# A change to a kernel

A Trainium2 kernel in Tile. Each change is traced through the code before it is run; then its result is given, and at the end why.

## The inputs

From the reference program:

~~~python
D_MODEL = 1024
BATCH = 1
SEQ = 256
DEPTH = 2
EXPAND = 2
D_INNER = EXPAND * D_MODEL
N_MEM = 256
EPS = 1e-6
NEG = -1e30
BIG = 1e30
POOL_WINDOWS = (2, 4, 8, 16)
POOL_WIDTH = 3 * D_INNER // 8
POOL_GROUP = POOL_WIDTH // len(POOL_WINDOWS)
RET_HEADS = 4
RET_DK = 128
RET_DV = 192
RET_CHUNK = 128
ROPE_BASE = 10000.0
MEM_HEADS = 4
MEM_DH = 128
MEM_WIDTH = MEM_HEADS * MEM_DH
NSA_HEADS = 12
NSA_KV = 2
NSA_HPG = NSA_HEADS // NSA_KV
NSA_DH = 128
CMP_BLOCK = 32
CMP_STRIDE = 16
CMP_HIDDEN = 256
SLC_BLOCK = 64
SLC_TOPK = 8
WINDOW = 512
NSA_QBLOCK = 32
REL_BUCKETS = 32
REL_MAX_DIST = 128
EVEN_SPLITS = (POOL_WIDTH, RET_HEADS * RET_DK, RET_HEADS * RET_DK, RET_HEADS * RET_DV, MEM_WIDTH, D_INNER)
ODD_SPLITS = (NSA_HEADS * NSA_DH,) + (NSA_KV * NSA_DH,) * 6 + (3 * NSA_HEADS, MEM_WIDTH, D_INNER)
EVEN_COLS = sum(EVEN_SPLITS)
ODD_COLS = sum(ODD_SPLITS)
GRID_W = 64
NA_HEADS = 8
NA_HEAD_DIM = 64
NA_WIN_ROWS = 8
NA_WIN_COLS = 16
MLA_HEADS = 8
MLA_Q_RANK = 384
def setup_inputs(seed=0):
    out = dict(first_inputs(seed))
    for name, value in second_inputs(seed + 1).items():
        if name != "x":
            out[name + "_2"] = value
    return out
def setup_inputs(seed=0):
    import zlib
    import numpy as np
    out = dict(_drawn_inputs(seed))
    spreads = {}
    factors = {'mem_norm_g': 8.0,
     'od_cmp_pe': 3.039,
     'od_cmp_b1': 8.0,
     'norm_mix_2': 7.392,
     'na_rpb_2': 6.171,
     'mla_q_norm_2': 8.0,
     'mla_kv_norm_2': 8.0,
     'norm_moe_2': 3.784,
     'norm_ple_2': 178.154,
     'norm_final_2': 181.211}
    for name, (base, spread) in spreads.items():
        noise = np.random.default_rng([zlib.crc32(name.encode()), seed]).standard_normal(out[name].shape)
        drawn = base * np.exp(spread * noise) if base else spread * noise
        out[name] = __import__('jax').numpy.asarray(drawn.astype(out[name].dtype))
    for name, factor in factors.items():
        out[name] = (out[name] * factor).astype(out[name].dtype)
    return out
~~~

## The kernel

This version passes the check below. Parts that the changes do not touch are left out, as marked.

~~~python
import math
from contextlib import ExitStack, nullcontext
import numpy as np
import concourse.bass as bass
import concourse.tile as tile
from concourse import mybir
F32 = mybir.dt.float32
FR = mybir.dt.float32r
BF = mybir.dt.bfloat16
AF = mybir.ActivationFunctionType
OP = mybir.AluOpType
AX = mybir.AxisListType
P = 128
S = 256
D = 1024
# ... lines 16 to 18 left out
def fr(ap):
    return ap.bitcast(FR)
# ... lines 21 to 67 left out
class Chunks:
    def __init__(self, tiles):
        self.tiles = tiles
# ... lines 71 to 85 left out
    A, out = declare(nc)
# ... lines 87 to 105 left out
def build(tc, A, out, phases="ABCDEF", taps=None, log=None, order=None, plan=None):
    nc = tc.nc
    V, AC, G, T, SY = nc.vector, nc.scalar, nc.gpsimd, nc.tensor, nc.sync
    with ExitStack() as ctx:
        slots = ctx.enter_context(tc.tile_pool(name="slots", bufs=NS))
        cp = ctx.enter_context(tc.tile_pool(name="cp", bufs=1))
# ... lines 112 to 119 left out
        def bank(name="b", tag="d"):
            bufs = {"d": 3, "s": 2, "t": 2, "o": 1}[tag]
            return pp.tile([P, 512], F32, tag=tag, bufs=bufs, name=nm(name))
        def small(n, name="s"):
            for size, bufs in ((8, 24), (32, 8), (64, 3), (128, 3), (256, 3)):
                if n <= size:
                    return wp.tile([P, size], F32, tag=f"sm{size}", bufs=bufs, name=nm(name))[:, 0:n]
        def w2(name, tag):
            return wp.tile([P, 512], F32, tag=tag, bufs={"p": 2, "pt": 2, "g": 2}[tag], name=nm(name))
# ... lines 129 to 138 left out
        def free(n=1):
            live[0] -= n
            event(-n, 0)
# ... lines 142 to 148 left out
        def add_load(key, src, kc, n):
            assert kc * n <= 2048
            specs[key] = (src, kc, n)
        def issue():
            key = order[issued[0]]
            src, kc, n = specs[key]
# ... lines 155 to 158 left out
        def load_beside(key):
            src, kc, n = specs[key]
# ... lines 161 to 165 left out
        def get(key):
            if key in beside:
                return Chunks(beside[key])
            if log is not None and key not in ring:
                order.append(key)
            while key not in ring:
                issue()
            return ring[key]
        def done(key):
            if key in beside:
                return
            del ring[key]
            live[0] -= 1
            event(0, 1)
        def rows(ap, r0, n, c0, w):
            return ap[r0 : r0 + n, c0 : c0 + w].rearrange("(k p) n -> p k n", p=P)
# ... lines 182 to 187 left out
        xr = cp.tile([P, 2, D], F32, name="xr")
        for tt in range(2):
# ... lines 190 to 198 left out
        mhalf = cp.tile([P, 16], F32, name="mhalf")
# ... lines 200 to 203 left out
        rc16 = cpk[:, 385:481].rearrange("p (c t) -> p c t", c=6)
        gcol = cpk[:, 481:NCP]
        def gc(key, i):
            o = GOFF[key] + i
            return gcol[:, o : o + 1]
# ... lines 209 to 214 left out
        def rstd_rows(src2, pin=False):
            ss = small(2, "ss")
            j0 = w2("sq", "g").bitcast(BF)
            j1 = w2("sq", "g").bitcast(BF)
            a = AC.activation(j0, src2[0], AF.Square, accum_out=ss[:, 0:1])
            b = V.tensor_tensor_reduce(j1, src2[1], src2[1], 1.0, 0.0, OP.mult, OP.add, ss[:, 1:2])
            if pin:
                tc.keep_in_program_order(a)
                tc.keep_in_program_order(b)
            return rstd_of(ss, 2, D)
        sums = {}
        def half_squares(h, src=None, key="x"):
            if h == 0:
                sums[key] = small(4, "ss")
            for tt in range(2):
                x_ = xr[:, tt, 512 * h : 512 * h + 512] if src is None else src[tt]
                AC.activation(junk.bitcast(BF), x_, AF.Square, accum_out=sums[key][:, 2 * h + tt : 2 * h + tt + 1])
            if h == 0:
                V.tensor_scalar(sums[key][:, 0:2], sums[key][:, 0:2], 1.0 / D, EPS, op0=OP.mult, op1=OP.add)
        def mean_squares(key="x"):
            ss = sums.pop(key)
            m = small(2, "ms")
            V.scalar_tensor_tensor(m, ss[:, 2:4], 1.0 / D, ss[:, 0:2], op0=OP.mult, op1=OP.add)
# ... lines 238 to 244 stand in the diff
                half_squares(0)
# ... lines 246 to 251 stand in the diff
                    prep(k0)
                b = bank("tp", "t")
                for i in range(n2):
                    for tt in range(2):
                        T.transpose(
                            b[:, i * 256 + tt * 128 : i * 256 + tt * 128 + 128],
                            srcs[tt][:, (k0 + i) * 128 : (k0 + i + 1) * 128],
                            ident,
                        )
                for i in range(n2):
                    k = k0 + i
# ... lines 263 to 289 stand in the diff
                self.uh, self.ul = ch(s8(name + "h")), ch(s8(name + "l"))
                self.gain = lambda k: gc(gkey, gi * 8 + k)
                self.u = ([self.uh], [self.ul])
# ... lines 293 to 311 stand in the diff
            a, b = src.shape[1], src.shape[2]
            h, l = (
                hp.tile([P, 1024], F32, tag=t, name=nm(t))[:, : a * b].rearrange("p (a b) -> p a b", a=a)
                for t in ("wh", "wl")
            )
            with behind(0):
                AC.activation(fr(h), src, AF.Copy)
# ... lines 319 to 331 stand in the diff
            h, l = split(w)
            kc = w.shape[1]
            for k in range(kc):
# ... lines 335 to 338 left out
        def proj_b(keys, u, evac, ku=0, nt=None):
            ct = 0
            for key in keys:
                w = get(key)
                m = w.shape[2] // 128
                for c in range(0, m, 2):
                    mm = min(2, m - c)
                    b = bank("mb")
# ... lines 347 to 350 left out
                done(key)
        def mm_a_acc(banks, w, n, u, ku, first, last):
            kc = w.shape[1]
            step = 2 if n > 256 else 4
            for k0 in range(0, kc, step):
                ks = min(step, kc - k0)
                h, l = split(w[:, k0 : k0 + ks, :])
                for tt in range(2):
                    o = banks[tt][:, :n]
                    sl = slice(tt * 128, tt * 128 + 128)
# ... lines 361 to 379 left out
        def copy_b(dst, off=0, scale=None, eng="act"):
# ... lines 381 to 389 left out
        def copy_a(dst, eng="dve", r=None):
# ... lines 391 to 398 left out
        def softmax_rows(sc, p, nb=None):
            mn, sm, rc = small(1, "mn"), small(1, "sum"), small(1, "rc")
            if nb is None:
                V.tensor_reduce(mn, sc, axis=AX.X, op=OP.min)
                AC.activation(p, sc, AF.Exp, bias=mn, scale=-1.0, accum_out=sm)
            else:
                V.tensor_tensor_reduce(p, sc, nb, 1.0, 3e38, OP.add, OP.min, mn)
                AC.activation(p, p, AF.Exp, bias=mn, scale=-1.0, accum_out=sm)
            V.reciprocal(rc, sm)
            V.tensor_scalar(p, p, rc, None, op0=OP.mult)
            return p
# ... lines 410 to 435 left out
        class Gated:
            def __init__(self, name):
                self.raw = [ch(s8(name + "r0")), ch(s8(name + "r1"))]
                self.sg = [ch(s8(name + "g0")), ch(s8(name + "g1"))]
                self.name = name
                self.yh, self.yl = [None, None], [None, None]
            def outputs(self, half):
                self.yh[half] = ch(s8(f"{self.name}h{half}"))
                self.yl[half] = ch(s8(f"{self.name}l{half}"))
            def r(self, c, n=1):
                return self.raw[c // 8][:, c % 8 : c % 8 + n, :]
            def g(self, c, n=1):
                return self.sg[c // 8][:, c % 8 : c % 8 + n, :]
            def gate(self, key, c):
                def ev(ct, ps, m):
                    th = w2("th", "g").rearrange("p (m t) -> p m t", m=2)
                    AC.activation(th, ps, AF.Tanh, scale=0.5)
                    V.scalar_tensor_tensor(self.g(c, 2), th, 1.0, ps, op0=OP.add, op1=OP.mult)
                proj_b([key], self.u, ev)
            def finish(self, c):
                r, g = flat2(self.r(c, 2)), flat2(self.g(c, 2))
                V.scalar_tensor_tensor(g, r, 0.5, g, op0=OP.mult, op1=OP.mult)
                h, l = (flat2(t[c // 8][:, c % 8 : c % 8 + 2, :]) for t in (self.yh, self.yl))
                AC.activation(fr(h), g, AF.Copy)
# ... lines 460 to 478 stand in the diff
        EG = [8, 10, 12, 14, 6, 4, 0, 2]
        EK = [2, 3, 1, 0]
        OG = [12, 14, 0, 2, 4, 6, 8, 10]
        OK = [3, 0, 1, 2]
        def loads_A():
            W = A["ev_w_in"][0]
            load_b("rq", W, 768, 512)
            add_load("ret_tab", A["c_apack"].rearrange("p (a n) -> p a n", a=1), 1, 1536)
            load_b("rk", W, 1280, 512)
            load_b("za", W, 0, 768)
            add_load("mem", A["mem"][0].rearrange("(a p) d -> p a d", p=P), 2, 1024)
            load_a("rv0", W, 1792, 512)
            load_b("rv1", W, 2304, 256)
            add_load("pool_w", rows(A["ev_pool_w"][0].rearrange("g k n -> (g k) n"), 0, 768, 0, 192), 6, 192)
            load_b("mk0", A["ev_w_mem_kv"][0], 0, 512)
            load_a("mv0", A["ev_w_mem_kv"][0], 512, 512)
# ... lines 495 to 498 left out
            load_b("mk1", A["od_w_mem_kv"][0], 0, 512)
# ... lines 500 to 518 left out
        def loads_mix(i):
# ... lines 520 to 525 left out
            for hf in range(2):
                add_load(f"qu{i}.{hf}", rows(A["mla_wq_up_2"][i], 0, 384, 384 * hf, 384), 3, 384)
            for hf in range(2):
                add_load(f"kvu{i}.{hf}", rows(A["mla_wkv_up_2"][i], 0, 256, 512 * hf, 512), 2, 512)
            load_b(f"ga{i}", W, 2208, 1024)
            load_b(f"gb{i}", W, 3232, 1024)
            for hf in range(2):
                add_load(f"na{i}.{hf}", rows(A["w_na_o_2"][i], 0, 512, 512 * hf, 512), 4, 512)
            for hf in range(2):
                add_load(f"ml{i}.{hf}", rows(A["w_mla_o_2"][i], 0, 512, 512 * hf, 512), 4, 512)
            load_out(f"mo{i}", A["w_out_2"][i], [0, 1])
        def loads_moe(i):
            for e in range(16):
                for q in range(4):
# ... lines 540 to 546 stand in the diff
            for h in range(2):
                load_a(f"pg{i}{h}", A["ple_gate_w_2"][i], 512 * h, 512)
        for ph in phases:
            if ph == "A":
                loads_A()
            elif ph in "BD":
                loads_mix("BD".index(ph))
# ... lines 554 to 560 stand in the diff
            rv = s8("rv")[:, 0:1536].rearrange("p (a n) -> p a n", a=2)
            def rot_evac(dst, scale):
                def ev(ct, ps, m):
                    rot = get("ret_tab")[:, 0, 0:512].rearrange("p (a t) -> p a t", a=2)
                    for i in range(m):
                        src = ps[:, i, :]
                        d = dst[:, ct + i, :]
                        t1 = w2("r1", "p")
                        for a, b in ((0, 64), (64, 0)):
                            V.tensor_tensor(
                                t1[a : a + 64, 256:512], src[b : b + 64, :], rot[a : a + 64, 1, :], op=OP.mult
                            )
                        V.tensor_tensor(t1[:, 0:256], src, rot[:, 0, :], op=OP.mult)
                        G.tensor_tensor(d, t1[:, 0:256], t1[:, 256:512], op=OP.add)
                        if scale is not None:
                            G.tensor_scalar(d, d, scale, None, op0=OP.mult)
# ... lines 577 to 579 left out
            dec = get("ret_tab")[:, 0, 512:1536].rearrange("p (h t) -> p h t", h=4)
            zp = s8("zp")[:, 0:1632].rearrange("p (c t) -> p c t", c=6)
            sv = s8("sv")[:, 0:1632].rearrange("p (c t) -> p c t", c=6)
            sw = s8("sw")[:, 0:1632].rearrange("p (c t) -> p c t", c=6)
            pl = s8("pl")[:, 0:1536].rearrange("p (c t) -> p c t", c=6)
            for t in (zp, sv, sw):
                G.memset(t[:, :, 0:16], 0.0)
            def za_evac(ct, ps, m):
                AC.activation(zp[:, ct : ct + m, 16:272], ps, AF.Copy)
            proj_b(parts("za", 3), u, za_evac)
            pieces = {
# ... lines 591 to 595 left out
            src = zp
            for lv in range(4):
                dst = (sv, sw)[lv % 2]
                c_lo = (0, 1, 3, 4)[lv]
                d = 1 << lv
                G.tensor_tensor(
# ... lines 602 to 613 stand in the diff
                            1.0 / (2 << lv),
                            zp[p0:p1, c, 32:272],
# ... lines 616 to 622 stand in the diff
            mu = norm_T([me[:, 0, :], me[:, 1, :]], "mem_norm_g", 0, "memT", pin=True)
            done("mem")
            def mem_kv():
                t = s8("memkv")
# ... lines 627 to 629 left out
            def mem_v(l, mv):
                proj_a(parts(f"mv{l}", 2), mu, copy_a(lambda tt: mv[:, tt, :]))
            Y = Gated("ye")
            Y.u = u
            rt = s8("ro")[:, 0:1536].rearrange("p (a n) -> p a n", a=2)
            def retention(h):
                b = bank("att", "s")
                T.matmul(b[:, 0:256], kT[:, h, 0:128], qT[:, h, :], start=True, stop=True)
                T.matmul(b[:, 256:384], kT[:, h, 128:256], qT[:, h, 128:256], start=True, stop=True)
                at = w2("at", "p")
                V.tensor_tensor(at[:, 0:256], b[:, 0:256], dec[:, h, :], op=OP.mult)
                V.tensor_tensor(at[:, 256:384], b[:, 256:384], dec[:, h, 0:128], op=OP.mult)
                o = bank("ro", "o")
                vs_ = slice(h * 192, h * 192 + 192)
                T.matmul(o[:, 0:192], at[:, 0:128], rv[:, 0, vs_], start=True, stop=True)
                T.matmul(o[:, 256:448], at[:, 128:256], rv[:, 0, vs_], start=True, stop=False)
                T.matmul(o[:, 256:448], at[:, 256:384], rv[:, 1, vs_], start=False, stop=True)
                st = small(12, "st")
                mvr = small(4, "mvr")
                for tt in range(2):
                    V.bn_stats(st[:, 6 * tt : 6 * tt + 6], o[:, 256 * tt : 256 * tt + 192])
                    V.bn_aggr(mvr[:, 2 * tt : 2 * tt + 2], st[:, 6 * tt : 6 * tt + 6])
                ve, rs = small(2, "ve"), small(2, "rs")
# ... lines 653 to 659 stand in the diff
                        rs[:, tt : tt + 1],
# ... lines 661 to 666 stand in the diff
                pw = get("pool_w")
                for half in range(2):
                    c0 = 3 * half
                    bk = [bank("pl") for _ in range(3)]
# ... lines 671 to 675 left out
                    ):
                        for oc, o0, o1, n0 in outs:
                            for j, (p0, p1, c) in enumerate(ks):
                                T.matmul(
                                    bk[oc][o0:o1, 0:256],
                                    pw[p0:p1, c, n0 : n0 + (o1 - o0)],
                                    pl[p0:p1, c, :],
# ... lines 683 to 685 left out
                    for j in range(3):
                        AC.activation(flat2(Y.r(c0 + j)), bk[j][:, 0:256], AF.Copy, scale=gc("pool_scale", c0 + j))
                done("pool_w")
# ... lines 689 to 699 stand in the diff
            retention(3)
            mem_v(0, mv0)
            free(2)
            done("ret_tab")
            for c in range(0, 6, 2):
                b = bank("rT", "t")
# ... lines 706 to 712 left out
                V.tensor_copy(flat2(Y.r(6 + c, 2)) if c == 0 else flat2(Y.r(6 + c, 2)), b)
            free()
            pool_products()
            rb = small(12, "rb")
            G.dma_start(rb[0:32, :], A["rel_bias"])
            ohb = small(256, "ohb")
            G.dma_start(ohb[0:32, :], A["c_ohb"])
            fb = bank("fb", "t")
            T.matmul(fb[0:12, 0:256], rb[0:32, :], ohb[0:32, :], start=True, stop=True)
            fs = w2("fs", "p")
            G.memset(fs[0:12, 0:128], BIGM)
# ... lines 724 to 732 stand in the diff
            for n, c in enumerate(EG):
                if n >= 4:
                    Y.gate(f"eg{c}.0", c)
                    Y.finish(EG[n - 4])
            for c in EG[4:]:
                Y.finish(c)
            free(6)
            out_proj("eo", Y.y(), EK, half_squares)
            free(4)
            tap("h1")
            u = norm_T([xr[:, 0, :], xr[:, 1, :]], "norm_g", 1, "uT1", rstd_x())
            mk1, mv1 = mem_kv()
            mem_k(1, mk1, 0)
            mem_k(1, mk1, 1)
            mem_v(1, mv1)
            free(2)
# ... lines 749 to 773 left out
            for a in range(2):
                G.memset(flat[:, :, :, 15:16], 0.0)
                for v in range(2):
                    s_ = kcv[:, a, v, :]
                    src = bass.AP(s_.tensor, s_.offset, [list(s_.ap[0]), [1, 32], [16, 15]])
# ... lines 779 to 781 left out
                for q in range(4):
                    w = get(f"cw{a}{q}")
                    for jj in range(8):
                        j = q * 8 + jj
                        q4 = j % 4
                        T.matmul(
# ... lines 788 to 792 left out
                            tile_position=(0, 32 * q4),
# ... lines 794 to 808 left out
                hT = small(64, "hT")
# ... lines 810 to 848 left out
            gls = small(256, "gls")
            V.tensor_copy(gls[0:36, :], gb_[0:36, 0:256])
            gbt = bank("glT", "t")
            for tt in range(2):
                T.transpose(gbt[:, 36 * tt : 36 * tt + 36], gls[0:36, 128 * tt : 128 * tt + 128], ident[0:36, 0:36])
            for tt in range(2):
                AC.activation(glg[:, tt, :], gbt[:, 36 * tt : 36 * tt + 36], AF.Tanh, scale=0.5)
                V.tensor_scalar(glg[:, tt, :], glg[:, tt, :], 1.0, 0.5, op0=OP.add, op1=OP.mult)
            V.tensor_scalar(glg[:, 0, 0:12], glg[:, 0, 0:12], rowm, None, op0=OP.mult)
            Y = Gated("yo")
            Y.u = u
            og = list(OG)
            def gates(n):
                for _ in range(n):
                    c = og.pop(0)
# ... lines 864 to 870 stand in the diff
                b = bank("nc", "t")
                sc = b[:, 0:192].rearrange("p (a h n) -> p a h n", a=2, h=6)
                pc = pcs[:, 512 * g : 512 * g + 512].rearrange("p (a h n) -> p a h n", a=2, h=8)
                G.memset(pc, BIGM)
                for tt, (c0, n) in enumerate(((159, 7), (31, 15))):
                    for hh in range(6):
                        h = 6 * g + hh
                        lq = qa[h // 8][:, h % 8, tt * 128 : tt * 128 + 128]
# ... lines 879 to 883 left out
                mn, sm = small(12, "mnc"), small(12, "smc")
                mn, sm = (x.rearrange("p (a h) -> p a h", a=2) for x in (mn, sm))
                V.tensor_reduce(mn, v, axis=AX.X, op=OP.min)
                V.tensor_tensor(v, v, mn.unsqueeze(3).to_broadcast([P, 2, 6, 16]), op=OP.subtract)
                AC.activation(v, v, AF.Exp, scale=-1.0)
# ... lines 889 to 901 left out
            def nsa_head(h):
# ... lines 903 to 912 left out
                for tt in (1, 0):
# ... lines 914 to 930 left out
                    pb = bank("npT", "t")
# ... lines 932 to 934 left out
                    pt = w2("npt", "pt")
                    AC.activation(pt[:, 0 : 2 * n], pb[:, 0 : 2 * n], AF.Copy)
                    for j in range(nb):
                        br, st = (j // 2, j % 2) if tt else (j, 0)
                        T.matmul(
                            o[:, tt * 128 : tt * 128 + 128],
                            VV[:, st, br, g * 128 : g * 128 + 128],
                            pt[:, j * 128 : j * 128 + 128],
                            start=False,
                            stop=(tt == 0 and j == nb - 1),
                        )
                V.tensor_copy(flat2(Y.r(h)), o[:, 0:256])
            def oq(q):
# ... lines 948 to 958 stand in the diff
                oq(q + 3)
                nsa_head(2 * q + 1)
                if q < 2:
                    Y.finish(OG[q])
            cmp_probs(1)
            free(1)
            for q in range(3, 6):
# ... lines 966 to 968 left out
                if q == 4:
                    free(2)
                    Y.outputs(0)
                    Y.finish(OG[2])
                    gates(1)
                if q == 5:
                    Y.finish(OG[3])
                    Y.finish(OG[4])
            free(1)
            free(4)
# ... lines 979 to 986 left out
            raw = Raw("norm_mix", 0, "uTm")
            def after(h):
                sl = slice(512 * h, 512 * h + 512)
# ... lines 990 to 1009 left out
        def gain_rows(g_ap):
            gbc = s8("gbc")[:, 0:1024]
            G.dma_start(gbc, g_ap.partition_broadcast(P))
            return gbc
        def phase_mix(i):
# ... lines 1015 to 1031 left out
            raw = s8("naE")[:, 0:1752].rearrange("p (h x) -> p h x", h=8)
            rp = A["rpb_rev"]
            for rl in range(2):
                o_ = rp.offset + 7439 - 218 - (i * 3720 + (5 - rl) * 31 + 15 + 465 * 7)
                src = bass.AP(rp.tensor, o_, [[1, 64], [465, 8], [1, 219]])
# ... lines 1037 to 1077 left out
            for h in range(8):
                r_ = raw[:, 7 - h, :]
                src = bass.AP(r_.tensor, r_.offset + 218, [list(r_.ap[0]), [-31, 6], [-1, 64]])
# ... lines 1081 to 1120 left out
            def na_scores(h):
                c, p0 = h // 2, 64 * (h % 2)
# ... lines 1123 to 1133 left out
            mv = s8("mlav")[:, 0:1024].rearrange("p (a h d) -> p a h d", a=2, h=8)
# ... lines 1135 to 1175 left out
            mqT, mkT = ch(s8("mlaqT")), ch(s8("mlakT"))
# ... lines 1177 to 1217 left out
        routers, mixes, final = {}, {}, {}
        class Router:
            def __init__(self, i):
                self.i = i
                self.wr = small(128, "wr").rearrange("p (k e) -> p k e", k=8)
                G.dma_start(self.wr, rows(A["w_router_2"][i], 0, D, 0, 16))
                o = GOFF["norm_moe"] + 8 * i
                V.tensor_tensor(
                    self.wr, self.wr, gcol[:, o : o + 8].unsqueeze(2).to_broadcast([P, 8, 16]), op=OP.mult
                )
                self.xT = s8("xT").rearrange("p (k t) -> p k t", k=8)
                self.lg = [bank("lg", "s"), bank("lg", "s")]
                pt = w2("pt", "p").rearrange("p (a d) -> p a d", a=2)
                G.dma_start(pt, A["p_2"][i, 0].rearrange("(a p) d -> p a d", p=P))
                b = bank("pT", "t")
                for k in range(2):
                    for tt in range(2):
                        T.transpose(b[:, 256 * k + 128 * tt : 256 * k + 128 * tt + 128], pt[:, tt, 128 * k : 128 * k + 128], ident)
                self.pT = w2("pT", "pt")
                AC.activation(self.pT, b, AF.Copy)
                self.pe = None
                self.parts = [(h, tt, k) for h in range(2) for tt in range(2) for k in range(2)]
# ... lines 1240 to 1253 left out
            def half(self, h):
                for k0 in range(4 * h, 4 * h + 4, 2):
                    b = bank("xT", "t")
                    for tt in range(2):
                        for q in range(2):
                            t = T.transpose(
                                b[:, q * 256 + tt * 128 : q * 256 + tt * 128 + 128],
                                xr[:, tt, (k0 + q) * 128 : (k0 + q + 1) * 128],
                                ident,
                            )
                    if k0 == 6:
                        with tc.issue_after(t.ins):
                            self.ple(1)
                    d = self.xT[:, k0 : k0 + 2, :].rearrange("p k t -> p (k t)")
                    if k0 % 4 == 0:
                        AC.activation(d, b, AF.Copy)
                    else:
                        V.tensor_copy(d, b)
                    for tt in range(2):
                        for k in (k0, k0 + 1):
                            self.last = T.matmul(
                                self.lg[tt][:, 0:16],
                                self.xT[:, k, tt * 128 : tt * 128 + 128],
                                self.wr[:, k, :],
                                start=(k == 0),
                                stop=(k == 7),
                            )
                half_squares(h)
            def choose(self):
# ... lines 1283 to 1288 left out
                for tt in range(2):
                    AC.activation(
# ... lines 1291 to 1294 left out
                        scale=r[:, tt : tt + 1],
# ... lines 1296 to 1317 left out
                src = aT
                for q in range(4):
# ... lines 1320 to 1322 left out
                    src = rep
# ... lines 1324 to 1334 left out
        def phase_moe(i):
# ... lines 1336 to 1341 left out
            def gather(xg, e0, n):
                oh = small(256, "ohr").rearrange("p (a e j) -> p a e j", a=2, e=4)
                pl = place.rearrange("p (a e) -> p a e", a=2)[:, :, e0 : e0 + n].unsqueeze(3).to_broadcast([P, 2, n, 32])
# ... lines 1345 to 1368 left out
            acc = [[bank("acc"), bank("acc")], [bank("acc"), bank("acc", "o")]]
            xg = xg_tiles()
            gather(xg, 0, 4)
            for e in range(16):
                e4 = e % 4
                hb = bank("hb", "s")
                for q in range(4):
                    ka, kb_ = f"x{i}.{e}.a{q}", f"x{i}.{e}.b{q}"
                    wa, wb = get(ka), get(kb_)
                    for kk in range(2):
                        k = q * 2 + kk
                        for j in range(4):
                            w = (wa, wb)[j // 2]
                            T.matmul(
# ... lines 1383 to 1387 left out
                                tile_position=(0, 32 * j),
# ... lines 1389 to 1400 left out
                hT = small(256, "hTs").rearrange("p (c n) -> p c n", c=4)
                V.scalar_tensor_tensor(hT, tv[:, :, 64:128], 0.5, th, op0=OP.mult, op1=OP.mult)
                o4 = small(256, "o4").rearrange("p (a q j) -> p a q j", a=2, q=4)
                for tt in range(2):
                    c = 16 * tt + e
                    G.tensor_scalar(
# ... lines 1407 to 1413 left out
                ob = bank("ohT", "t")
# ... lines 1415 to 1417 left out
                    )
                oT = small(256, "oT")
                V.tensor_copy(oT, ob[:, 0:256])
# ... lines 1421 to 1426 stand in the diff
                    w = get(kc_)
                    for kk in range(2):
                        k = 2 * q + kk
                        for nh in range(2):
                            j = 2 * nh + kk
                            T.matmul(
                                yb[32 * j : 32 * j + 32, :],
                                hT[:, k % 4, 32 * (k // 4) : 32 * (k // 4) + 32],
                                w[:, kk, nh * 512 : nh * 512 + 512],
                                start=(q == 0),
                                stop=(q == 3),
                                tile_position=(0, 32 * j),
                            )
                    done(kc_)
                ys = w2("ys", "pt")
                V.tensor_copy(ys, yb)
                for nh in range(2):
                    for tt in range(2):
                        p0 = 64 * nh
                        T.matmul(
                            acc[tt][nh],
# ... lines 1448 to 1461 stand in the diff
            rh = small(2, "rh")
            V.tensor_scalar(rh, rstd_x(), 0.5, None, op0=OP.mult)
            for h in range(2):
                def ev(tt, ps, h=h):
                    tg = w2("tg", "g")
                    AC.activation(tg, ps, AF.Tanh, scale=rh[:, tt : tt + 1])
                    V.scalar_tensor_tensor(tg, tg, 1.0, pe[:, tt, h * 512 : h * 512 + 512], op0=OP.add, op1=OP.mult)
                    xs = xr[:, tt, h * 512 : h * 512 + 512]
                    V.scalar_tensor_tensor(xs, tg, 0.5, xs, op0=OP.mult, op1=OP.add)
# ... lines 1471 to 1477 stand in the diff
                    raw.half(h)
                half_squares(h)
                if h == 0 and i == 1:
                    for tt in range(2):
                        V.tensor_tensor(final["xg"][:, tt, :], xr[:, tt, 0:512], final["gain"][:, 0:512], op=OP.mult)
            free(3)
            if i == 0:
                mixes[1] = (raw, None)
            tap(f"xple{i}")
        for ph in phases:
# ... lines 1488 to 1493 left out
            elif ph == "F":
                r = rstd_x()
                gbc = final["gain"]
                for tt in range(2):
                    o = final["xg"][:, tt, :]
# ... lines 1499 to 1518 left out
        A = {
            name: nc.dram_tensor(f"in_{name}", a.shape, mybir.dt.from_np(a.dtype), kind="ExternalInput").ap()
            for name, a in given.items()
        }
# ... lines 1523 to 1527 left out
    A, out = declare(nc)
    with tile.TileContext(nc, schedule_with_timeline_sim=True) as tc:
        build(tc, A, out, plan=plan)
    r = run_bass_kernel_spmd(nc, [{f"in_{name}": a for name, a in given.items()}], core_ids=[0])
    return r.results[0]["out_0"]
~~~

## The check

Each version is built for the chip and then run in the instruction-level simulator with its race detector on. The run must end, and the outputs must be finite and agree with the reference within bounds. A version can fail by a data race, a semaphore race, a deadlock, NaN or inf, wrong values, a read of memory that it has not written, or a refusal by the build. The simulator fills memory that was never written with NaN and refuses most reads of bytes that still belong to an earlier tile. Tile gives a tile its slot at its first write; tiles of one tag take their slots in the order in which the code first writes them, while other ready work may be reordered; a deadlock over slots is found when the kernel is built. The race detector takes semaphore waits and drains, with what follows from them, as order. Queue order serves between TensorE's matmuls and transposes, except in the row-tile case below; on another engine it does not order a compute instruction's write after an earlier compute instruction's read, whatever the distance. It also counts as data races, when nothing orders them, two engines on one PSUM bank and 32-partition quadrant, reads included; two matmuls from different row tiles of one tiling mode into one bank and quadrant; and two Pool instructions in which different Q7 cores both read or both write the same 16 partitions, the cores being counted from each operand's start partition. A wait on an engine's compute instruction covers its earlier compute instructions. Most reads of SBUF or PSUM bytes last written under another tensor's name are refused, padding included.

## Change 1, to the kernel above

~~~diff
--- before.py
+++ after.py
@@ -238,7 +238,7 @@
             return m
         def power(m):
             r = small(2, "rstd")
-            G.tensor_tensor(r, m, mhalf[:, 0:2], op=OP.pow)
+            sums["pow"] = G.tensor_tensor(r, m, mhalf[:, 0:2], op=OP.pow).ins
             return r
         def rstd_x():
             if "x" not in sums:
@@ -246,6 +246,7 @@
                 half_squares(1)
             return power(mean_squares())
         def transposed_split(srcs, nk, gcol_of, uh, ul, prep=None):
+            his, los = [], []
             for k0 in range(0, nk, 2):
                 n2 = min(2, nk - k0)
                 if prep is not None:
@@ -263,27 +264,28 @@
                     src = b[:, i * 256 : i * 256 + 256]
                     g = gcol_of(k)
                     if g is None:
-                        AC.activation(fr(uh[:, k, :]), src, AF.Copy)
-                        V.tensor_tensor(fr(ul[:, k, :]), src, uh[:, k, :], op=OP.subtract)
+                        hi = AC.activation(fr(uh[:, k, :]), src, AF.Copy)
+                        lo = V.tensor_tensor(fr(ul[:, k, :]), src, uh[:, k, :], op=OP.subtract)
                     else:
-                        AC.activation(fr(uh[:, k, :]), src, AF.Copy, scale=g)
-                        V.scalar_tensor_tensor(fr(ul[:, k, :]), src, g, uh[:, k, :], op0=OP.mult, op1=OP.subtract)
+                        hi = AC.activation(fr(uh[:, k, :]), src, AF.Copy, scale=g)
+                        lo = V.scalar_tensor_tensor(fr(ul[:, k, :]), src, g, uh[:, k, :], op0=OP.mult, op1=OP.subtract)
+                    his.append(hi.ins)
+                    los.append(lo.ins)
+            return his, los
         def ch(t, nk=8):
             return t[:, 0 : nk * 256].rearrange("p (k t) -> p k t", t=256)
         def back(ap, start, step, n):
             return bass.AP(ap.tensor, ap.offset + start, [list(ap.ap[0]), [-step, n]])
         def flat2(ap):
             return ap.rearrange("p m t -> p (m t)")
-        def scaled(src2, r, lead):
+        def scaled(src2, r):
             t = s8("xn")
             xn = [t[:, 0:1024], t[:, 1024:2048]]
             def prep(k0):
                 if k0 in (0, 2):
                     sl = slice(0, 256) if k0 == 0 else slice(256, 1024)
-                    a = AC.activation(xn[0][:, sl], src2[0][:, sl], AF.Copy, scale=r[:, 0:1])
-                    b = V.tensor_scalar(xn[1][:, sl], src2[1][:, sl], r[:, 1:2], None, op0=OP.mult)
-                    marks[0][:] = [a.ins, lead]
-                    marks[1][:] = [b.ins, lead]
+                    AC.activation(xn[0][:, sl], src2[0][:, sl], AF.Copy, scale=r[:, 0:1])
+                    V.tensor_scalar(xn[1][:, sl], src2[1][:, sl], r[:, 1:2], None, op0=OP.mult)
             return xn, prep
         class Raw:
             def __init__(self, gkey, gi, name):
@@ -293,19 +295,22 @@
             def half(self, h, src2=None):
                 src2 = [xr[:, 0, :], xr[:, 1, :]] if src2 is None else src2
                 sl = slice(4 * h, 4 * h + 4)
-                transposed_split(
+                return transposed_split(
                     [t[:, 512 * h : 512 * h + 512] for t in src2],
                     4,
                     lambda k: self.gain(4 * h + k),
                     self.uh[:, sl, :],
                     self.ul[:, sl, :],
                 )
-        def norm_T(src2, gkey, gi, name, r=None, pin=False, lead=0):
+        def norm_T(src2, gkey, gi, name, r=None, pin=False, lead=None):
             if r is None:
                 r = rstd_rows(src2, pin)
             uh, ul = ch(s8(name + "h")), ch(s8(name + "l"))
-            xn, prep = scaled(src2, r, lead)
-            transposed_split(xn, 8, lambda k: gc(gkey, gi * 8 + k), uh, ul, prep)
+            xn, prep = scaled(src2, r)
+            his, los = transposed_split(xn, 8, lambda k: gc(gkey, gi * 8 + k), uh, ul, prep)
+            if lead:
+                marks[0][:] = [his[k] for k in lead[0]]
+                marks[1][:] = [los[k] for k in lead[1]]
             free()
             return ([uh], [ul])
         def split(src):
@@ -319,13 +324,10 @@
             with behind(1):
                 V.tensor_tensor(fr(l), src, h, op=OP.subtract)
             return fr(h), fr(l)
-        marks = [[None, 0], [None, 0]]
+        marks = [[], []]
         def behind(engine):
             m = marks[engine]
-            if m[1] == 0:
-                return nullcontext()
-            m[1] -= 1
-            return tc.issue_after(m[0])
+            return tc.issue_after(m.pop(0)) if m else nullcontext()
         def uc(u, k):
             return fr(u[0][k // 8][:, k % 8, :]), fr(u[1][k // 8][:, k % 8, :])
         def mm_b_tile(o, w, u, ku=0):
@@ -460,19 +462,26 @@
                 G.tensor_tensor(fr(l), g, h, op=OP.subtract)
             def y(self):
                 return (self.yh, self.yl)
-        def mem_head(h, xqT, mkT, mv, Y):
-            ps = []
+        def mem_scores(h, xqT, mkT):
             b = bank("ms", "s")
             for tt in range(2):
                 sc = b[:, 256 * tt : 256 * tt + 256]
                 T.matmul(sc, xqT[:, h, tt * 128 : tt * 128 + 128], mkT[:, h, :], start=True, stop=True)
-            for tt in range(2):
-                ps.append(softmax_rows(b[:, 256 * tt : 256 * tt + 256], small(256, "p")))
+            return [softmax_rows(b[:, 256 * tt : 256 * tt + 256], small(256, "p")) for tt in range(2)]
+        def mem_values(h, ps, mv, Y):
             pt = pT_of(ps)
             o = bank("mo", "o")
             for mt in range(2):
                 T.matmul(o[:, :256], mv[:, mt, h * 128 : h * 128 + 128], pt[:, mt, :], start=(mt == 0), stop=(mt == 1))
             V.tensor_copy(flat2(Y.r(12 + h)), o[:, :256])
+        class Ahead:
+            def __init__(self):
+                self.values = None
+            def __call__(self, scores=None, values=None):
+                ps = None if scores is None else scores()
+                if self.values is not None:
+                    self.values()
+                self.values = None if values is None else lambda: values(ps)
         def tap(name):
             if taps is not None and name in taps:
                 SY.dma_start(taps[name], xr)
@@ -540,7 +549,12 @@
                     add_load(f"x{i}.{e}.a{q}", rows(A["moe_w1_2"][i, e], 256 * q, 256, 0, D), 2, D)
                     add_load(f"x{i}.{e}.b{q}", rows(A["moe_w3_2"][i, e], 256 * q, 256, 0, D), 2, D)
                 for q in range(4):
-                    add_load(f"x{i}.{e}.c{q}", rows(A["moe_w2_2"][i, e], 256 * q, 256, 0, D), 2, D)
+                    if e < 15:
+                        add_load(f"x{i}.{e}.c{q}", rows(A["moe_w2_2"][i, e], 256 * q, 256, 0, D), 2, D)
+                    else:
+                        add_load(
+                            f"x{i}.{e}.c{q}", rows(A["moe_w2_2"][i, e], 512 * (q % 2), 512, 512 * (q // 2), 512), 4, 512
+                        )
                 if e == 13:
                     for hf in range(2):
                         add_load(f"pw{i}.{hf}", rows(A["ple_w_2"][i], 0, 256, 512 * hf, 512), 2, 512)
@@ -554,7 +568,7 @@
             elif ph in "CE":
                 loads_moe("CE".index(ph))
         def phase_A():
-            u = norm_T([xr[:, 0, :], xr[:, 1, :]], "norm_g", 0, "uT", lead=2)
+            u = norm_T([xr[:, 0, :], xr[:, 1, :]], "norm_g", 0, "uT", lead=([0, 3, 7], [0, 3, 7]))
             rqk = s8("rqk")
             qT = rqk[:, 0:1024].rearrange("p (h t) -> p h t", h=4)
             kT = rqk[:, 1024:2048].rearrange("p (h t) -> p h t", h=4)
@@ -602,12 +616,12 @@
                     dst[:, c_lo:6, 16:272], src[:, c_lo:6, 16:272], src[:, c_lo:6, 16 - d : 272 - d], op=OP.add
                 )
                 src = dst
-            def pool_means():
-                for lv in range(4):
-                    dst = (sv, sw)[lv % 2]
-                    for c, p0, p1 in pieces[lv]:
-                        V.tensor_tensor(pl[p0:p1, c, 0:16], dst[p0:p1, c, 16:32], rc16[p0:p1, c, :], op=OP.mult)
-                        V.tensor_tensor(pl[p0:p1, c, 0:16], pl[p0:p1, c, 0:16], zp[p0:p1, c, 16:32], op=OP.subtract)
+            def pool_means(lv, after):
+                dst = (sv, sw)[lv % 2]
+                for c, p0, p1 in pieces[lv]:
+                    G.tensor_tensor(pl[p0:p1, c, 0:16], dst[p0:p1, c, 16:32], rc16[p0:p1, c, :], op=OP.mult)
+                    G.tensor_tensor(pl[p0:p1, c, 0:16], pl[p0:p1, c, 0:16], zp[p0:p1, c, 16:32], op=OP.subtract)
+                    with tc.issue_after(after):
                         V.scalar_tensor_tensor(
                             pl[p0:p1, c, 16:256],
                             dst[p0:p1, c, 32:272],
@@ -616,7 +630,8 @@
                             op0=OP.mult,
                             op1=OP.subtract,
                         )
-                free(3)
+                if lv == 3:
+                    free(3)
             proj_a(parts("rv0", 2), u, copy_a(lambda tt: rv[:, tt, 0:512], "act"))
             proj_a(parts("rv1", 1), u, copy_a(lambda tt: rv[:, tt, 512:768], "act"))
             me = get("mem")
@@ -653,7 +668,7 @@
                 V.tensor_scalar(ve, mvr[:, 1:4:2], EPS, None, op0=OP.add)
                 G.tensor_tensor(rs, ve, mhalf[:, 0:2], op=OP.pow)
                 for tt in range(2):
-                    V.tensor_scalar(
+                    last = V.tensor_scalar(
                         rt[:, tt, vs_],
                         o[:, 256 * tt : 256 * tt + 192],
                         mvr[:, 2 * tt : 2 * tt + 1],
@@ -661,6 +676,7 @@
                         op0=OP.subtract,
                         op1=OP.mult,
                     )
+                return last.ins
             def exq(part):
                 proj_b([f"exq.{part}"], u, copy_b(xq, 2 * part, scale=-(128.0 ** -0.5)))
             def pool_products():
@@ -689,11 +705,14 @@
                 free()
             xq = s8("xq")[:, 0:1024].rearrange("p (h t) -> p h t", h=4)
             mk0, mv0 = mem_kv()
-            pool_means()
             exq(0)
             retention(0)
             exq(1)
-            retention(1)
+            last = retention(1)
+            pool_means(0, last)
+            pool_means(1, last)
+            pool_means(2, last)
+            pool_means(3, last)
             mem_k(0, mk0, 0)
             retention(2)
             mem_k(0, mk0, 1)
@@ -724,9 +743,11 @@
             AC.activation(fs[0:12, 127:383], fb[0:12, 0:256], AF.Copy, scale=-1.0)
             fd = dp.tile([12, 384], F32, name="fd")
             G.dma_start(fd[:, 0:383], fs[0:12, 0:383])
+            ahead = Ahead()
             for h in range(4):
-                mem_head(h, xq, mk0, mv0, Y)
+                ahead(lambda: mem_scores(h, xq, mk0), lambda ps, h=h: mem_values(h, ps, mv0, Y))
                 Y.gate(f"eg{EG[h]}.0", EG[h])
+            ahead()
             free(2)
             Y.outputs(1)
             Y.outputs(0)
@@ -864,7 +885,9 @@
                     Y.gate(f"og{c}.0", c)
             qa = [ch(s8("nsaq0")), ch(s8("nsaq1"))]
             proj_b(parts("oxq", 2), u, copy_b(qa[1], 4, scale=-(128.0 ** -0.5)))
-            mem_ = [lambda h=h: mem_head(h, qa[1][:, 4:8, :], mk1, mv1, Y) for h in range(4)]
+            ahead = Ahead()
+            def mem_head(h):
+                ahead(lambda: mem_scores(h, qa[1][:, 4:8, :], mk1), lambda ps: mem_values(h, ps, mv1, Y))
             pcT = s8("pcT")[:, 0:1024].rearrange("p (g i a t) -> p g i a t", g=2, i=2, a=2)
             pcs = s8("pcs")
             def cmp_probs(g):
@@ -948,11 +971,12 @@
                 proj_b([f"oq.{q}"], u, copy_b(qa[q // 4], (2 * q) % 8, scale=-(128.0 ** -0.5)))
             for q in range(3):
                 oq(q)
-                mem_[q]()
+                mem_head(q)
             cmp_probs(0)
             gates(1)
-            mem_[3]()
+            mem_head(3)
             gates(1)
+            ahead()
             Y.outputs(1)
             for q in range(3):
                 nsa_head(2 * q)
@@ -1421,6 +1445,8 @@
                 if e4 == 3 and e < 15:
                     xg = xg_tiles()
                     gather(xg, e + 1, 4)
+                if e == 15:
+                    break
                 yb = bank("yb", "s")
                 for q in range(4):
                     kc_ = f"x{i}.{e}.c{q}"
@@ -1448,14 +1474,34 @@
                             oT[p0 : p0 + 64, tt * 128 : tt * 128 + 128],
                             ys[p0 : p0 + 64, :],
                             start=(e == 0),
-                            stop=(e == 15),
+                            stop=False,
                         )
             raw = Raw("norm_ple", i, "uTp")
             for nh in range(2):
+                yb = bank("yb", "s")
+                for q in range(2):
+                    kc_ = f"x{i}.15.c{2 * nh + q}"
+                    w = get(kc_)
+                    for kk in range(4):
+                        T.matmul(
+                            yb[32 * kk : 32 * kk + 32, :],
+                            hT[:, kk, 32 * q : 32 * q + 32],
+                            w[:, kk, :],
+                            start=(q == 0),
+                            stop=(q == 1),
+                            tile_position=(0, 32 * kk),
+                        )
+                    done(kc_)
+                ys = w2("ys", "pt")
+                V.tensor_copy(ys, yb)
+                for tt in range(2):
+                    T.matmul(acc[tt][nh], oT[:, tt * 128 : tt * 128 + 128], ys, start=False, stop=True)
                 for tt in range(2):
                     xs = xr[:, tt, nh * 512 : (nh + 1) * 512]
                     V.tensor_tensor(xs, acc[tt][nh], xs, op=OP.add)
-                raw.half(nh)
+                his, los = raw.half(nh)
+                if nh == 0:
+                    marks[0][:] = his[3:]
                 half_squares(nh)
             tap(f"xmoe{i}")
             u = raw.u
@@ -1471,7 +1517,8 @@
                 if h == 0 and i == 0:
                     raw = Raw("norm_mix", 1, "uTm")
                 if h == 0 and i == 1:
-                    final["gain"] = gain_rows(A["norm_final_2"])
+                    with tc.issue_after(sums["pow"]):
+                        final["gain"] = gain_rows(A["norm_final_2"])
                     final["xg"] = s8("xg").rearrange("p (a d) -> p a d", a=2)[:, :, 0:512]
                 proj_a(parts(f"pg{i}{h}", 2), u, ev)
                 if i == 0:
~~~

### Trace

1. Hunks in order.
- `power` stores the Pool instruction in `sums["pow"]`.
- `transposed_split` returns lists of ACT and DVE instructions.
- `scaled` and `norm_T` change `lead`; `marks` becomes two lists, which `behind` pops.
- `mem_head` splits into `mem_scores`, `mem_values` and `Ahead`; this touches tags sm256, "s", "t" and "o".
- The `c{q}` loads of expert 15 change to 512 rows by 512 columns.
- `pool_means` moves its 16-column edges to Pool and takes `after`; it is called after `retention(1)`, so `free(3)` comes later.
- `retention` returns its last instruction.
- Both callers use `Ahead`.
- The MoE loop breaks at e = 15, and the down projection is redone per `nh`.
- `marks[0]` is set from `raw.half(0)`.
- The final gain DMA gets an `issue_after`.

2. `sums["pow"]`: can the new key disturb the sums? `mean_squares` pops only `key="x"`, and `rstd_x` tests `"x" not in sums`. The gain line runs right after `V.tensor_scalar(rh, rstd_x(), ...)`, so the stored instruction is that pow. The DMA is issued by Pool, the engine of the mark. The pow depends only on earlier code, and no later slot tile feeds it. The edge points forward.

3. `marks`: `his` holds ACT instructions and `los` DVE ones. `norm_T` passes nk = 8, so indices 0, 3 and 7 exist. The first three `split` calls pop them, each list on its own engine; the fourth gets `nullcontext()`. `raw.half` passes nk = 4, so `his[3:]` is one entry. The next printed split of that path is in `proj_a(parts("pg..."))`. No normalisation copy reads a weight split, so these edges cannot close a ring through data.

4. `Ahead` closures. In phase A, `lambda: mem_scores(h, ...)` runs inside the call, so h is current; the values lambda binds `h=h`. In phase B, h is the argument of `mem_head`. `lambda: values(ps)` closes over locals of one call. Trips: call 0 does scores 0; call 1 does scores 1, then values 0; call 3 does scores 3, then values 2; `ahead()` does values 3. Each head is done once, before `free(2)` in A and before `Y.outputs(1)` in B. No printed finish of chunks 12 to 15 comes earlier.

5. Is sm256 short? It has 3 slots, and heads 0 and 1 together want 4 `p` tiles: A0, A1, B0, B1. B1's first write, the Exp, needs A0's release, which needs the transposes in `pT_of(ps)` for head 0. The code places these later, but they read A0 and A1, not B1, and other ready work may be reordered ahead of B1. Their output needs a "t" bank and a pt tile, neither of which waits for B1. In phase B, `cmp_probs(0)` takes "t" banks between scores 2 and values 2; its printed lines need neither `p3` tile. The lines of `pT_of` and part of `cmp_probs` are left out. Printed dependencies show a stall, no ring.

6. "s" banks: the scores bank of head 1 is read by its own min and Exp. B1's Exp waits as in step 5, holding one "s" bank, while values 0 uses "o". Two "s" banks suffice.

7. Expert 15 arithmetic. `rows(..., 512 * (q % 2), 512, 512 * (q // 2), 512)` gives [128, 4, 512], and 4 * 512 = 2048 passes the assert. Key `c{2*nh+q}` has rows from 512q and columns from 512nh. Chunk kk is hidden chunk 4q + kk, and `hT[:, kk, 32*q : 32*q+32]` equals the old `hT[:, k % 4, 32 * (k // 4)]`. First trip: q=0, kk=0 is chunk 0 into partitions 0-31. Last: q=1, kk=3 is chunk 7 into 96-127. Each quadrant gets start at q=0 and stop at q=1. The Trainium skill's PSUM page says groups in different quadrants of one bank are independent, so the four starts do not clear each other.

8. Does the final matmul sum properly? Four partial blocks lie in ys, and `oT` on all 128 partitions is the right side only if its four 32-row copies agree. `o4` is viewed with q=4, and the old code used rows 0-63 for nh=0 and 64-127 for nh=1, two kk blocks each. So every copy already served as the same combine matrix. The lines filling it are partly left out. hT and oT come from e=15 before `break`, and the rest of the loop body is only the old down projection.

9. Row tiles in acc. For e < 15, acc[tt][1] is written from rows 64-127; now a 128-row matmul writes the same bank. The mode differs, so the row-tile rule does not name it directly. There is a wait too: the new matmul reads ys, which DVE copied after waiting for yb matmuls. If those stand behind e=14's acc matmuls on TensorE, that wait covers them. Accumulation stays open: start only at e=0, stop at 15.

10. DVE adds acc[tt][0] into xr while TensorE fills yb for nh=1 and acc[tt][1]: other banks. `raw.half(0)` reads columns 0-511, already added. "s" holds two yb banks, "pt" two ys. Expert 15 needs no further sm256 tile, so hT and oT can stay. `Raw` now takes two slots before the last c loads are done; these loads are issued through the ring, whose plan lines are left out. `raw.half(0)` does not need c2, c3, so they do not wait on each other in a ring.

11. `pool_means`. Values are unchanged: the in-place subtract reads the product just written. Level 2 writes sv from c=3 and level 3 sw from c=4, all before these reads as before. `after` is a DVE instruction and only the DVE op lies in the block. `retention(1)` does not read xq or pl, so by data the later release of zp, sv and sw does not block what it waits for.

12. Pool cores. Pieces split 192-wide groups, so some probably start at partition 64 (`pieces` is left out). The whole-tile adds put partitions 64-79 on core 4; a piece from 64 counts them on core 0. The Trainium skill's GPSIMD page says such a read needs the producer's semaphore. The accesses to sv, sw and zp are true RAW on tiles, which Tile covers with waits. The two edge ops of one piece start at the same partition. Does a piece at 64 followed by a full-height piece clash without a wait? They write different chunks c of pl, so the bytes are disjoint. But the check counts partitions alone for two Pool instructions, so without a wait this pair would be a race, though as a memory race it is not one. All operands are SBUF and fp32, with no PSUM for Pool.

13. Weighing: no failure follows from printed lines. Most exposed is the Pool edge read of `dst` across cores, closed by the RAW wait on the tile; next comes sm256 with four wanted tiles, closed by the transposes of `ps` not needing the fourth. The forecast is a pass, with a Pool race as the main alternative.

Verdict before the run: it passes the check (chance of passing: 68 in 100).

### Result

The version passed the check.

## Why change 1 passed

A near version read memory that it had not written, or went out of bounds:

~~~text
RuntimeError: Attempt to read data for sbuf tensor yor1_454_3010 (id: 373) accessed memory that's potentially conflicting with
  - w_kk1.0_401_2605 (line 138, 
~~~

From that version to this one (the hunks that bear on the fault; 18 others are left out):

~~~diff
--- before.py
+++ after.py
@@ -965,4 +977,5 @@
             mem_head(3)
             gates(1)
+            ahead()
             Y.outputs(1)
             for q in range(3):
~~~

The easiest place to break was the deferral in `Ahead`: each call runs its own scores but the previous head's values. In the second caller `mem_head(0)` to `mem_head(3)` write, through `V.tensor_copy(flat2(Y.r(12 + h)), ...)`, only chunks 12, 13 and 14. Chunk 15 waits for the bare `ahead()` placed before `Y.outputs(1)`.

`OG` begins 12, 14. At q = 1, `Y.finish(OG[q])` is `finish(14)`, which reads `self.r(14, 2)`: chunks 14 and 15, the last two blocks of `raw[1]`.

The near version lacks that `ahead()`, so nothing writes chunk 15. Its message names a read of `yor1_454_3010`, which matches the tile `yo` + `r1`, in conflict with `w_kk1.0_401_2605`. The reader is likely `finish(14)`, since the message does not print it; the bytes are likely left by an earlier weight in that slot. No hunk for the first caller's `ahead()` is printed here. The 18 other hunks are left out, as not bearing on the fault.

The deciding rule, a refusal to read bytes still belonging to an earlier tile, comes from the check and the message. The kernel before the change wrote all four chunks, because `mem_head` then did scores and values in one call. No chip run is shown.

The trace in hindsight. Step 4 decided it: "`ahead()` does values 3", and no printed finish of chunks 12 to 15 precedes it. Its reasoning holds, but steps 4 and 5 place the second caller in "phase B", which is wrong: that caller uses `mk1` and `mv1`, locals of `phase_A`, so both callers stand in `phase_A`, and phase B is `phase_mix`. Step 13 named the Pool edge read as most exposed; the near run points at the flush of step 4 instead.

Steps 5, 8, 10 and 12 leaned on left-out lines: `pT_of` and part of `cmp_probs`, the filling of `o4`, the load plan, and `pieces`. The pass settles, for this check, that the three sm256 slots do not deadlock when the kernel is built, that the four `oT` copies agree well enough, and that the Pool pair of step 12 was not flagged. It settles nothing for a chip.

To carry over. When a change defers each item's second half to the next call, count the halves at every caller and check that a final flush runs before the first read of the last item's output.
